# A change to a kernel

A Trainium2 kernel in raw Bass. Each change is traced through the code before it is run; then its result is given, and at the end why.

## The inputs

From the reference program:

~~~python
D_MODEL = 1024
BATCH = 1
SEQ = 1024
DEPTH = 1
DEC_BATCH = 8
DEC_SEQ = 8
PAST_LEN = 2048
PAGE_SIZE = 128
MIX_WIDTH = D_MODEL
DA_WIDTH = MIX_WIDTH // 2
DA_HEAD_DIM = 64
DA_HEADS = DA_WIDTH // (2 * DA_HEAD_DIM)
HG_WIDTH = MIX_WIDTH - DA_WIDTH
HG_EXPAND = 128
HG_HEADS = HG_WIDTH // HG_EXPAND
HG_DV = HG_WIDTH // HG_HEADS
HG_CHUNK = 64
Q_BLOCK = 128
N_GROUPS = 4
EXPERTS_PER_GROUP = 4
N_EXPERTS = N_GROUPS * EXPERTS_PER_GROUP
TOP_K_INNER = 2
EXPERT_FF = D_MODEL // 4
IN_COLS = 3 * DA_WIDTH + 4 * HG_WIDTH
EPS = 1e-6
NEG_INF = -1e30
kernel_name = "hymba_diffattn_hgrn2_hiermoe_step"
~~~

The reference program's inputs, by name, type and shape:

~~~text
x_prompt: float32 [1, 1024, 1024]
x_sample: float32 [8, 8, 1024]
cache_k: float32 [1, 160, 128, 4, 128]
cache_v: float32 [1, 160, 128, 4, 128]
state_hgrn: float32 [1, 8, 4, 128, 128]
page_table: int32 [8, 16]
norm1_w: float32 [1, 1024]
w_in: float32 [1, 1024, 3584]
q_norm_w: float32 [1, 64]
k_norm_w: float32 [1, 64]
lambda_q1: float32 [1, 64]
lambda_k1: float32 [1, 64]
lambda_q2: float32 [1, 64]
lambda_k2: float32 [1, 64]
subln_w: float32 [1, 128]
hg_lb: float32 [2, 512]
hg_norm_w: float32 [1, 128]
w_out: float32 [1, 1024, 1024]
norm2_w: float32 [1, 1024]
w_router_grp: float32 [1, 1024, 4]
b_router_grp: float32 [1, 4]
w_router_exp: float32 [1, 1024, 16]
b_router_exp: float32 [1, 16]
w_gate: float32 [1, 16, 1024, 256]
w_up: float32 [1, 16, 1024, 256]
w_down: float32 [1, 16, 256, 1024]
~~~

## The kernel

This version passes the check below. Parts that the changes do not touch are left out, as marked.

~~~python
from contextlib import ExitStack
import concourse.bass as bass
from concourse import mybir
F32 = mybir.dt.float32
F32R = mybir.dt.float32r
I32 = mybir.dt.int32
U8 = mybir.dt.uint8
ALU = mybir.AluOpType
ACT = mybir.ActivationFunctionType
AX = mybir.AxisListType
D = 1024
KD = D // 128
SEQ = 1024
NT = SEQ // 128
DB, DS = 8, 8
NS = DB * DS
TOK = SEQ + NS
TILES = NT + 1
GROUPS = [(0, 384), (384, 384), (768, 320)]
HEADS = 4
# ... lines 21 to 24 left out
NE, NG, EG = 16, 4, 4
# ... lines 26 to 28 left out
UP, DOWN = KD * 2 * FF, FC * D
# ... lines 30 to 42 left out
        self.eng, self.sem, self.n, self.turn, self.per = eng, sem, 0, 0, 0
# ... lines 44 to 54 left out
def rows(t):
    return 128 if t < NT else NS
def cols(t):
    return slice(t * 128, t * 128 + rows(t))
def build(nc, a, out):
    with ExitStack() as ctx:
        m = Named()
        sb = lambda n, s, dt=F32: ctx.enter_context(nc.sbuf_tensor(n, s, dt))
# ... lines 63 to 65 left out
        m.n1w = sb("n1w", [128, KD])
        m.n2w = sb("n2w", [128, KD])
        m.qw = sb("qw", [128, 1])
        m.kw = sb("kw", [128, 1])
        m.subw = sb("subw", [128, 1])
        m.hgw = sb("hgw", [128, 1])
# ... lines 72 to 89 stand in the diff
                norm_phase(nc, a, m)
                proj_phase(nc, a, out, m)
                attention_phase(nc, a, out, m)
            heads_and_decode_phase(nc, a, out, m)
        with ExitStack() as late:
            sb = lambda n, s, dt=F32: late.enter_context(nc.sbuf_tensor(n, s, dt))
# ... lines 96 to 102 left out
            m.expert_in = [late.enter_context(nc.semaphore(f"expert_in{r}")) for r in range(RING)]
            mix_phase(nc, a, m)
            moe_phase(nc, a, out, m)
def scope(nc, ctx):
    sb = lambda n, s, dt=F32: ctx.enter_context(nc.sbuf_tensor(n, s, dt))
    made = []
    def sem(n):
        made.append(ctx.enter_context(nc.semaphore(n)))
        return made[-1]
    sem.made = made
# ... lines 113 to 116 left out
def load_expert(sp, a, m, n):
    e, r = n % NG * EG + n // NG, n % RING
    up = m.ring[:, r * UP:r * UP + UP].rearrange("p (k f) -> p k f", k=KD)
# ... lines 120 to 128 left out
def norm_phase(nc, a, m):
    with ExitStack() as ctx:
        sb, sem = scope(nc, ctx)
# ... lines 132 to 134 left out
        xt = sb("n_xt", [128, 2, KD, 128])
# ... lines 136 to 155 left out
        block = ctx.enter_context(nc.Block())
        xp = a.x_prompt[0, :, :].rearrange("(t p) d -> t p d", p=128)
        SMALL = [(m.n1w[:, :], a.norm1_w[0, :].rearrange("(c p) -> p c", p=128)),
# ... lines 159 to 163 left out
                 (m.subw[:, :], column(a.subln_w[0, :], 128)),
                 (m.hgw[:, :], column(a.hg_norm_w[0, :], 128)),
                 (hb[:, :, :], a.hg_lb.rearrange("l (h p) -> p l h", p=128))]
        SMALL += [(lam[:, n, :], v[0, :].partition_broadcast(128)) for n, v in
                  enumerate((a.lambda_q1, a.lambda_k1, a.lambda_q2, a.lambda_k2))]
        @block.gpsimd
        def _(pool):
# ... lines 171 to 186 left out
            def rest(t, u, n):
                pool.wait_ge(rounded, t + 1)
                tok = bass.ds(t * 128, n)
                pool.tensor_tensor(m.xl[:, :, tok], xt[:, u, :, 0:n], m.xh[:, :, tok], ALU.subtract).then_inc(split, 1)
# ... lines 191 to 193 left out
            rest(NT, 0, NS)
# ... lines 195 to 197 left out
        def _(sp):
            def load(t, u, free):
                if free is not None:
                    sp.wait_ge(xs_ready, free)
                n = 128 if not isinstance(t, int) or t < NT else NS
# ... lines 203 to 206 left out
            with nc.allow_non_contiguous_dma("small weight vectors"):
                for dst, src in SMALL:
                    sp.dma_start(dst, src).then_inc(w_in, 16)
# ... lines 210 to 214 left out
        def _(act):
# ... lines 216 to 236 left out
            scale_tile(NT, 0, NS, NT // 2)
# ... lines 238 to 241 left out
        def _(pe):
# ... lines 243 to 258 left out
            transpose_tile(NT, 0, NS)
        @block.vector
        def _(dve):
# ... lines 262 to 267 left out
            step(dve.tensor_scalar(m.subw[:, :], m.subw[:, :], 1.0 - LAM_INIT, None, ALU.mult))
# ... lines 269 to 271 left out
            for n in range(2):
                step(dve.tensor_tensor(hb[:, n, :], hb[:, n, :], hm[:, :], ALU.subtract))
            step.wait()
            dve.sem_inc(small, 1)
            def evacuate(t, u, n):
# ... lines 277 to 283 left out
                dve.tensor_copy(m.xh[:, :, bass.ds(t * 128, n)], xt[:, u, :, 0:n]).then_inc(rounded, 1)
# ... lines 285 to 287 left out
            evacuate(NT, 0, NS)
            dve.wait_ge(small_exp, 2)
            step(dve.tensor_tensor(prod[:, 0, 0:1], dots[:, 1:2], dots[:, 0:1], ALU.subtract))
            step(dve.tensor_tensor(hs[:, :], hb[:, 0, :], hb[:, 1, :], ALU.add))
            step.wait()
            step(dve.tensor_scalar(m.coef[:, 1:2], prod[:, 0, 0:1], LAM_INIT, None, ALU.subtract))
# ... lines 294 to 299 left out
def proj_phase(nc, a, out, m):
# ... lines 301 to 304 left out
    with ExitStack() as ctx:
        sb, sem = scope(nc, ctx)
        w = sb("p_w", [128, 2, KD, 128])
        wh, wl = sb("p_wh", [128, 2, KD, 128], F32R), sb("p_wl", [128, 2, KD, 128], F32R)
        wv = sb("p_wv", [128, KD, 256])
        wvh, wvl = sb("p_wvh", [128, KD, 256], F32R), sb("p_wvl", [128, KD, 256], F32R)
# ... lines 311 to 317 left out
        v_stored = m.v_stored
# ... lines 319 to 321 left out
        block = ctx.enter_context(nc.Block())
        @block.sync
        def _(sp):
            with sp.Fori(0, HEADS) as t:
                for n in range(NC):
                    sp.wait_ge(w_ready, t * NC + n + 1)
                    sp.sem_inc(sp_gate, 1)
                    sp.dma_start(w[:, n, :, :], w_in_d[:, :, bass.ds(t * 128 + FIRST[n], 128)]).then_inc(w_in[n], 16)
                    if n == 1:
                        sp.wait_ge(wv_ready, t + 1)
                        sp.sem_inc(sp_gate, 1)
                        for j, c in enumerate(FIRST_V):
                            sp.dma_start(wv[:, :, j * 128:j * 128 + 128], w_in_d[:, :, bass.ds(t * 128 + c, 128)]).then_inc(wv_in, 16)
        @block.gpsimd
        def _(pool):
# ... lines 337 to 340 left out
            zi = m.zi[:, 0:SEQ, :].rearrange("h (t p) e -> h p t e", p=128)
            pool.sem_inc(v_left, 1)
            with pool.Fori(0, HEADS) as t:
                pool.wait_ge(v_read, t * TILES + TILES + 2)
                pool.sem_inc(gate, 1)
                pool.dma_start(vp[t, :, :, :], vs[:, 0:NT, 0:128]).then_inc(v_stored, 16)
                pool.dma_start(vsm[t, :, :], vs[0:NS, NT, 0:128]).then_inc(v_stored, 16)
                pool.dma_start(zi[t, :, :, :], vs[:, 0:NT, 128:256]).then_inc(v_stored, 16)
                pool.dma_start(m.zi[t, SEQ:TOK, :], vs[0:NS, NT, 128:256]).then_inc(v_stored, 16)
                pool.wait_ge(v_stored, t * 64 + 64)
                pool.sem_inc(v_left, 1)
        @block.tensor
        def _(pe):
            def project(t, n):
# ... lines 355 to 357 left out
                for k in range(KD):
                    for i, (left, right) in enumerate(((wh, m.xh), (wh, m.xl), (wl, m.xh))):
                        for g, (c0, w0) in enumerate(GROUPS):
                            ins = pe.matmul(m.ps[:, 3 * u + g, 0:w0], left[:, u, k, :], right[:, k, c0:c0 + w0],
                                            start=(k == 0 and i == 0), stop=(k == KD - 1 and i == 2))
                ins.then_inc(z_done, 1)
            def project_v(t, j):
                pe.wait_ge(v_read, t * TILES + j + (2 if j == 0 else 1))
                for k in range(KD):
                    for i, (left, right) in enumerate(((m.xh, wvh), (m.xh, wvl), (m.xl, wvh))):
                        ins = pe.matmul(m.ps[0:rows(j), 6 + j % 2, 0:256], left[:, k, cols(j)], right[:, k, :],
                                        start=(k == 0 and i == 0), stop=(k == KD - 1 and i == 2))
# ... lines 370 to 379 left out
        def _(act):
            def round_w(t, n):
                act.wait_ge(w_in[n], t * 16 + 16)
                act.wait_ge(z_done, t * NC + n + 1)
                act.activation(wh[:, n, :, :], w[:, n, :, :], ACT.Copy).then_inc(w_rounded, 1)
# ... lines 385 to 391 stand in the diff
            with act.Fori(0, HEADS) as t:
                round_w(t, 0)
                round_w(t, 1)
                act.wait_ge(wv_in, t * 32 + 32)
# ... lines 396 to 400 left out
        def _(dve):
            def rest_of_w(t, n):
                dve.wait_ge(w_rounded, t * NC + n + 1)
                dve.tensor_tensor(wl[:, n, :, :], w[:, n, :, :], wh[:, n, :, :], ALU.subtract).then_inc(w_ready, 1)
# ... lines 405 to 407 left out
            with dve.Fori(0, HEADS) as t:
# ... lines 409 to 411 left out
                dve.tensor_tensor(wvl[:, :, :], wv[:, :, :], wvh[:, :, :], ALU.subtract).then_inc(wv_ready, 1)
# ... lines 413 to 416 left out
def attention_phase(nc, a, out, m):
# ... lines 418 to 420 left out
    with ExitStack() as ctx:
        sb, sem = scope(nc, ctx)
        sq, sk, rq, rk, qT, kT = (sb(f"a_{n}", [128, TOK]) for n in ("sq", "sk", "rq", "rk", "qT", "kT"))
        v = sb("a_v", [128, NT, 128])
        kt = sb("a_kt", [128, TILES, 128])
        P = sb("a_P", [128, 2, SEQ])
        A = sb("a_A", [128, SEQ])
        AT = sb("a_AT", [128, SEQ])
        oT = sb("a_oT", [128, SEQ])
        so = sb("a_so", [128, SEQ])
        ro = sb("a_ro", [128, SEQ])
# ... lines 432 to 434 left out
        w = sb("a_w", [128, KD, 128])
        wh, wl = sb("a_wh", [128, 2, KD, 128], F32R), sb("a_wl", [128, 2, KD, 128], F32R)
        zs = sb("a_zs", [128, TOK])
# ... lines 438 to 454 left out
        head_done = sem("a_head_done")
        dve_step = sem("a_dve_step")
        old_sems, m.old_sems = m.old_sems, sem.made
        block = ctx.enter_context(nc.Block())
        flat = m.ps[:, :, :].rearrange("p b n -> p (b n)")
        @block.sync
        def _(sp):
# ... lines 462 to 465 left out
            with sp.Fori(0, HEADS) as h:
                def load_w(n):
                    sp.wait_ge(w_ready, h * NZ + n + 1)
                    sp.sem_inc(sp_gate, 1)
                    sp.dma_start(w[:, :, :], w_in_d[:, :, bass.ds(h * 128 + FIRST[n], 128)]).then_inc(w_in, 16)
# ... lines 471 to 477 left out
                sp.dma_start(ks[h, :, :], kt[0:NS, NT, :]).then_inc(stored, 16)
# ... lines 479 to 481 left out
        def _(pool):
# ... lines 483 to 486 left out
            with pool.Fori(0, HEADS) as h:
                pool.wait_ge(q_ready, h + 1)
                for mm in range(2):
                    o = m.qbd[64 * mm:64 * mm + 64, :, h, 8 * mm:8 * mm + 8]
                    i = qT[64 * mm:64 * mm + 64, SEQ:TOK].rearrange("p (b t) -> p b t", b=DB)
# ... lines 492 to 494 left out
                pool.tensor_copy(m.kS[:, h, :], kT[:, SEQ:TOK]).then_inc(saved, 1)
                pool.wait_ge(saved, h * 3 + 3 + 1)
                for n in range(NZ):
                    pool.wait_ge(z_read, h * UNITS + 3 * n + 3 + 1)
                    pool.sem_inc(pool_gate, 1)
# ... lines 500 to 505 stand in the diff
                for (c0, w0), b in zip(GROUPS, banks):
                    last = pe.matmul(m.ps[:, b, 0:w0], m.halves[:, :], s[:, c0:c0 + w0], start=True, stop=True)
                last.then_inc(meaned[n], 1)
            def prepare(h):
                if not (isinstance(h, int) and h == 0):
                    pe.wait_ge(exp_done, h * 16)
                for n, sn in enumerate((sq, sk)):
                    pe.wait_ge(squared[n], h + 1)
                    mean(n, sn, (3 * n, 3 * n + 1, 3 * n + 2))
            def head(h, prepare_next):
                pe.wait_ge(k_ready, h + 1)
                for t in range(TILES):
                    last = pe.transpose(m.ps[0:rows(t), 3 + t // 4, t % 4 * 128:t % 4 * 128 + 128],
                                        kT[:, cols(t)], m.ident[:, :])
                last.then_inc(kt_done, 1)
                pe.wait_ge(kt_ready, h + 1)
                def project(q):
                    if q == 0:
                        pe.wait_ge(o_read, h + 1)
                    n, (c0, w0) = q // 3, GROUPS[q % 3]
# ... lines 526 to 528 left out
                    for k in range(KD):
                        for j, (left, right) in enumerate(((wh, m.xh), (wh, m.xl), (wl, m.xh))):
                            ins = pe.matmul(m.ps[:, 7, 0:w0], left[:, n % 2, k, :], right[:, k, c0:c0 + w0],
                                            start=(k == 0 and j == 0), stop=(k == KD - 1 and j == 2))
                    ins.then_inc(z_done, 1)
                def score(i):
                    L = (i + 1) * 128
                    for mm in range(2):
                        if i:
                            pe.wait_ge(exp_done, h * 16 + 2 * i - 1 + mm)
                        for c in range(0, L, 512):
                            w0 = min(512, L - c)
                            last = pe.matmul(m.ps[:, 2 * mm + c // 512, 0:w0],
                                             qT[64 * mm:64 * mm + 64, i * 128:i * 128 + 128],
                                             kT[64 * mm:64 * mm + 64, c:c + w0], start=True, stop=True)
# ... lines 544 to 576 left out
        @block.scalar
        def _(act):
            act.sem_inc(o_read, 1)
            act.sem_inc(o_squared, 1)
            act.sem_inc(z_read, 1)
# ... lines 582 to 588 stand in the diff
                    act.wait_ge(meaned[n], h + 1)
                    for (c0, w0), b in zip(GROUPS, banks):
                        last = act.activation(rr[:, c0:c0 + w0], m.ps[:, b, 0:w0], ACT.Ln, bias=m.eps[:, :])
                    last.then_inc(ms_read[n], 1)
                    act.wait_ge(ms_read[n], h + 1)
                    act.activation(rr[:, :], rr[:, :], ACT.Exp, scale=-0.5).then_inc(r_ready[n], 1)
            def head(h, last):
# ... lines 596 to 598 left out
                def read_unit(q):
                    if q % 3 == 0:
                        act.wait_ge(z_left, h * NZ + q // 3 + 1)
                    c0, w0 = GROUPS[q % 3]
                    act.wait_ge(z_done, h * UNITS + q + 1)
                    act.activation(zs[:, c0:c0 + w0], m.ps[:, 7, 0:w0], ACT.Copy).then_inc(z_read, 1)
                def read_o(g):
                    act.wait_ge(av_done, h * NT + 4 * g + 4)
                    act.activation(oT[:, g * 512:g * 512 + 512], m.ps[:, 6, :], ACT.Copy)
                    return act.activation(so[:, g * 512:g * 512 + 512], m.ps[:, 6, :], ACT.Square)
                round_w(0)
                def exps(i):
                    L = (i + 1) * 128
# ... lines 612 to 616 left out
                for i in range(NT):
                    act.wait_ge(at_done, h * NT + i + 1 + 1)
                    L = (i + 1) * 128
# ... lines 620 to 627 left out
                    if i == 3:
                        act.wait_ge(head_done, h + 1)
# ... lines 630 to 637 left out
                for g in range(2):
                    ins = act.activation(ro[:, g * 512:g * 512 + 512], m.ps[:, 6 + g, :], ACT.Ln, bias=m.eps[:, :])
                ins.then_inc(o_read, 1)
                act.wait_ge(o_read, h + 1 + 1)
                act.activation(ro[:, :], ro[:, :], ACT.Exp, scale=-0.5).then_inc(ro_ready, 1)
# ... lines 643 to 646 left out
            head(HEADS - 1, True)
        @block.vector
        def _(dve):
            step = Steps(dve, dve_step)
# ... lines 651 to 657 stand in the diff
                dve.wait_ge(r_ready[1], h + 1)
                dve.scalar_tensor_tensor(kT[:, :], zk, m.kw[:, :], rk[:, :], ALU.mult, ALU.mult).then_inc(k_ready, 1)
            def head(h, prepare_next):
                dve.wait_ge(stored, h * 32 + 1)
# ... lines 662 to 664 left out
                dve.tensor_copy(kt[0:NS, NT, :], m.ps[0:NS, 5, 0:128]).then_inc(kt_ready, 1)
                def maxes(i):
                    L = (i + 1) * 128
# ... lines 668 to 674 left out
                def rest_of_w(n):
                    dve.wait_ge(w_rounded, h * NZ + n + 1)
                    dve.tensor_tensor(wl[:, n % 2, :, :], w[:, :, :], wh[:, n % 2, :, :], ALU.subtract).then_inc(w_ready, 1)
                maxes(0)
                rest_of_w(0)
                for i in range(NT):
                    L = (i + 1) * 128
# ... lines 682 to 690 left out
                                             ALU.mult, ALU.add).then_inc(a_ready, 1)
                    if i + 1 < NT:
                        maxes(i + 1)
                    if i in (1, 3):
# ... lines 695 to 701 stand in the diff
                step.begin(h, 42)
                head(h, lambda: prepare(h + 1))
                step.end(HEADS - 1)
            head(HEADS - 1, lambda: None)
def heads_and_decode_phase(nc, a, out, m):
    W = SEQ // 2
    WS = W + NS
    UT = W // 128
    UNITS = 2 * HEADS
    BLOCK = 32
# ... lines 712 to 718 stand in the diff
        z = {n: sb(f"h_z{n}", [128, WS]) for n in "fqg"}
        si, ti, xi, sh, gt = (sb(f"h_{n}", [128, BLOCK], I32) for n in ("si", "ti", "xi", "sh", "gt"))
        mask = sb("h_mask", [128, BLOCKED, BLOCK], U8)
        diag = sb("h_diag", [128, BLOCK])
        keep = sb("h_keep", [128, WS])
        tiny = sb("h_tiny", [128, 1])
        sn, b, bk, oT, so, q, kk = (sb(f"h_{n}", [128, WS]) for n in ("sn", "b", "bk", "oT", "so", "q", "kk"))
# ... lines 726 to 735 left out
        vblk = sb("h_vblk", [NS, DB, 128])
# ... lines 737 to 752 left out
        K = sb("d_K", [128, KR, PG, 512])
        V = sb("d_V", [128, VR, PG, 512])
# ... lines 755 to 773 left out
        k_in = [sem(f"d_k_in{n}") for n in range(KR)]
        dv_in = [sem(f"d_v_in{n}") for n in range(VR)]
# ... lines 776 to 784 left out
        qd = nc.dram_tensor("qd", (DB, 128, HEADS * 32), F32, kind="Internal").ap()
        qd_out = sem("d_qd_out")
        block = ctx.enter_context(nc.Block())
# ... lines 788 to 792 left out
        def wide(n):
            return WS if n % 2 else W
# ... lines 795 to 798 left out
        def rounds(n):
            return ((0, W), (W, NS)) if n % 2 else ((0, W),)
# ... lines 801 to 803 left out
            even = ("ket0",), ("mean0", "mean1"), ("u", "out0")
            keys_in, last_means, states_in = odd if n % 2 else even
            turns += [(n, name) for name in keys_in if n < UNITS]
            turns += [(n - 1, name) for name in last_means if n]
            turns += [(n, name) for name in states_in if n < UNITS]
# ... lines 809 to 815 stand in the diff
            c = 1 << lv
            wd = wide(n) if lv < SAMPLE_LEVELS else W
            x = t[:, 0:wd].rearrange("p (n two c) -> p n two c", two=2, c=c)
            return x[:, :, 0, :], x[:, :, 1, :], x[:, :, 0, c - 1:c].to_broadcast([128, wd // (2 * c), c])
        def level_cols(i):
            return i % 3 * (UT + 1) * BLOCK
        def load_z(eng, n, name, place):
            h, c0 = n // 2, n % 2 * W
            eng.dma_start(z[name][:, 0:wide(n)], m.zT[place, h, :, c0:c0 + wide(n)]).then_inc(z_in[name], 16)
        def load_v(eng, n):
            h, u = n // 2, n % 2
            zi = m.zi[h, u * W:u * W + W, :].rearrange("(t p) e -> p t e", p=128)
            eng.dma_start(v[:, u, 0:UT, :], zi).then_inc(v_in[u], 16)
            if u:
                eng.dma_start(v[0:NS, u, UT, :], m.zi[h, SEQ:TOK, :]).then_inc(v_in[u], 16)
        def load_states(eng, h):
            for n in range(DB):
                eng.dma_start(vblk[n * DS:n * DS + DS, n, :], m.zi[h, SEQ + n * DS:SEQ + n * DS + DS, :]).then_inc(vblk_in, 16)
            eng.dma_start(Ss[:, :, :], a.state_hgrn[0, :, h, :, :].rearrange("b k v -> k b v")).then_inc(s_in, 16)
        @block.sync
        def _(sp):
# ... lines 837 to 847 left out
            def load_keys(g):
                pages = pages_of[g] = page_numbers(g)
                if g >= KR:
                    sp.wait_ge(kt_ready, g - KR + 1)
                for j, page in enumerate(pages):
                    sp.dma_start(K[:, g % KR, j, :], kc[page, :, :]).then_inc(k_in[g % KR], 16)
            def load_values(g):
                pages = pages_of.pop(g)
                if g >= VR:
                    sp.wait_ge(group_done, g - VR + 1)
                for j, page in enumerate(pages):
                    sp.dma_start(V[:, g % VR, j, :], vc[page, :, :]).then_inc(dv_in[g % VR], 16)
# ... lines 860 to 869 left out
            def next_keys(n, i):
                g = (n + 1) * NPG + KR + i
                if g < DB * NPG:
                    load_keys(g)
            def next_values(n, i):
                g = n * NPG + VR + i
                if g < DB * NPG:
                    load_values(g)
            for g in range(KR):
                load_keys(g)
            sp.dma_start(qd.rearrange("n p m -> p n m"), m.qbd[:, :, :, :].rearrange("p n h t -> p n (h t)")).then_inc(qd_out, 16)
            load_keys(KR)
# ... lines 882 to 886 left out
            for g in range(VR):
                load_values(g)
            for g in range(KR + 1, NPG + KR):
# ... lines 890 to 903 left out
        def _(pool):
# ... lines 905 to 917 left out
            pool.memset(keep[:, 0:W].rearrange("p (n c) -> p n c", c=128)[:, :, 0:1], 0.0).then_inc(pool_step, 1)
            pool.memset(keep[:, W:WS].rearrange("p (n c) -> p n c", c=DS)[:, :, 0:1], 0.0).then_inc(pool_step, 1)
# ... lines 920 to 933 left out
            for n in range(UNITS):
                u, w = n % 2, wide(n)
# ... lines 936 to 947 left out
        def _(pe):
            def strips(n, i, left, right, some):
                c0 = level_cols(i)
                for t in range(some):
                    for s in range(4 if t < UT else 2):
                        c = slice(t * 128 + s * BLOCK, t * 128 + s * BLOCK + BLOCK)
                        ins = pe.matmul(m.ps[BLOCK * s:BLOCK * s + BLOCK, LEV, c0 + t * BLOCK:c0 + t * BLOCK + BLOCK],
# ... lines 955 to 984 left out
            def turn_keys(n):
# ... lines 986 to 991 left out
                if n % 2:
                    pe.wait_ge(o_read, before(n))
                    pe.transpose(m.ps[0:NS, turn_bank(n, "ket1"), 0:128], sn[:, W:WS], m.ident[:, :]).then_inc(ket_done, 1)
# ... lines 995 to 1004 left out
            def sample_states(n):
# ... lines 1006 to 1009 left out
                for g in range(2):
                    pe.matmul(m.ps[:, turn_bank(n, f"us{g}"), :], ket[0:NS, UT, :],
                              vblk[:, 4 * g:4 * g + 4, :].rearrange("p b e -> p (b e)"), start=True, stop=True).then_inc(us_done, 1)
            def output(n):
# ... lines 1014 to 1027 left out
                if u:
                    p = m.ps[:, turn_bank(n, "out1"), :]
                    for i in range(DB):
                        pe.matmul(p[:, i * DS:i * DS + DS], Ss[:, i, :], qe[:, u, W + i * DS:W + i * DS + DS],
                                  start=(i == 0), stop=False, skip_group_check=True)
                    pe.matmul(p[:, 0:NS], v[0:NS, u, UT, :], AT[0:NS, UT, 0:NS], start=False, stop=True,
                              skip_group_check=True).then_inc(o_done, 1)
            def mean(n):
                for i, (c, w) in enumerate(rounds(n)):
# ... lines 1037 to 1040 left out
            def score(n):
# ... lines 1042 to 1053 left out
                for h in range(HEADS):
                    ins = pe.matmul(m.ps[32 * h:32 * h + 32, NEW, 0:DS], m.qbd[:, n, h, :],
                                    m.kS[:, h, n * DS:n * DS + DS], start=True, stop=True)
# ... lines 1057 to 1065 left out
            def values(n, g):
                i = n * NPG + g
                pe.wait_ge(pt_ready, i + 1)
                pe.wait_ge(dv_in[i % VR], (i // VR + 1) * PG * 16)
                if g == 0:
                    pe.wait_ge(new_read, n + 1)
                for j in range(PG):
                    for h in range(HEADS):
                        ins = pe.matmul(m.ps[32 * h:32 * h + 32, NEW, 384:512], PT[:, i % 2, j * 128 + 32 * h:j * 128 + 32 * h + 32],
                                        V[:, i % VR, j, h * 128:h * 128 + 128],
# ... lines 1076 to 1109 left out
            pe.matmul(m.ps[:, S0, 0:HEADS * NS], m.ones[:, :], P[:, 0:HEADS * NS], start=True, stop=True).then_inc(d_meaned, 1)
        @block.scalar
        def _(act):
            def gates(n):
                w = wide(n)
# ... lines 1115 to 1127 left out
            def logs(n):
                w, h = wide(n), n // 2
# ... lines 1130 to 1137 left out
            def decays(n):
                u, w = n % 2, wide(n)
# ... lines 1140 to 1146 left out
                bp = b[:, 0:W].rearrange("p (n c) -> p n c", c=128)[:, :, 127:128]
                act.activation(eB[:, u, 0:UT].unsqueeze(2), bp, ACT.Exp)
                if u:
                    bs = b[:, W:WS].rearrange("p (n c) -> p n c", c=DS)[:, :, DS - 1:DS]
# ... lines 1151 to 1160 left out
            def level_exps(n, first, last):
                for lv in range(first, last):
                    wd = wide(n) if lv < SAMPLE_LEVELS else W
# ... lines 1164 to 1166 left out
            def turned_keys(n):
# ... lines 1168 to 1173 left out
                if n % 2:
                    act.wait_ge(ket_done, before(n) + 2)
                    act.activation(ket[0:NS, UT, :], m.ps[0:NS, turn_bank(n, "ket1"), 0:128], ACT.Copy).then_inc(ket_read, 1)
            def assemble(n):
# ... lines 1178 to 1186 left out
                for s in range(4):
                    some = tiles(n) if s < 2 else UT
                    c = slice(s * BLOCK, s * BLOCK + BLOCK)
                    ins = act.activation(AT[c, 0:some, c], ATc[c, 0:some, :], ACT.Copy)
                ins.then_inc(at_ready, 1)
            def squares(n):
                if n:
                    act.wait_ge(normed, n)
                for i, (c, w) in enumerate(rounds(n)):
                    act.wait_ge(o_done, before(n) + i + 1)
                    p = m.ps[:, turn_bank(n, f"out{i}"), 0:w]
                    act.activation(oT[:, c:c + w], p, ACT.Copy)
# ... lines 1199 to 1209 left out
            def norm(n):
                for i, (c, w) in enumerate(rounds(n)):
# ... lines 1212 to 1214 left out
                w = wide(n)
# ... lines 1216 to 1267 left out
            w = HEADS * NS
            act.wait_ge(o_ready, DB)
            act.activation(P[:, 0:w], m.kS[:, :, :].rearrange("p h t -> p (h t)"), ACT.Square).then_inc(o_squared, 1)
# ... lines 1271 to 1276 left out
        def _(dve):
            step = Steps(dve, dve_step)
            def queries(n):
                w = wide(n)
                dve.wait_ge(sig["q"], n + 1)
                dve.tensor_tensor(q[:, 0:w], q[:, 0:w], z["q"][:, 0:w], ALU.mult).then_inc(q_ready, 1)
            def cumulate(n):
                w = wide(n)
# ... lines 1285 to 1288 left out
            def with_keys(n):
                w = wide(n)
                dve.wait_ge(b_ready, n + 1)
                dve.wait_ge(lnk_ready, n + 1)
                dve.tensor_tensor(bk[:, 0:w], b[:, 0:w], bk[:, 0:w], ALU.subtract).then_inc(bk_ready, 1)
                dve.wait_ge(bk_ready, n + 1)
                dve.wait_ge(kk_ready, n + 1)
                for c0, c1, c in ((0, W, 128), (W, WS, DS))[0:1 + n % 2]:
                    ends = b[:, c0:c1].rearrange("p (n c) -> p n c", c=c)[:, :, c - 1:c].to_broadcast([128, (c1 - c0) // c, c])
                    ins = dve.tensor_tensor(sn[:, c0:c1].rearrange("p (n c) -> p n c", c=c), ends,
                                            bk[:, c0:c1].rearrange("p (n c) -> p n c", c=c), ALU.subtract)
                ins.then_inc(kd_sub, 1)
            def subs(n, lv):
# ... lines 1302 to 1306 left out
                dve.tensor_tensor(xe, br, ke, ALU.subtract)
                dve.tensor_tensor(xo, bo, br, ALU.subtract).then_inc(sub_done, 1)
# ... lines 1309 to 1347 left out
            def finish(n):
                w = wide(n)
                dve.wait_ge(ro_ready, n + 1)
                dve.scalar_tensor_tensor(oT[:, 0:w], oT[:, 0:w], m.hgw[:, :], so[:, 0:w], ALU.mult, ALU.mult).then_inc(normed, 1)
                dve.wait_ge(normed, n + 1)
                dve.wait_ge(g_ready, n + 1)
                dve.tensor_tensor(gate_of(n), oT[:, 0:w], gate_of(n), ALU.mult).then_inc(gated, 1)
            def keys(n, g):
                i = n * NPG + g
                dve.wait_ge(k_in[i % KR], (i // KR + 1) * PG * 16)
                if g == 0 and n:
                    dve.wait_ge(scored, n)
                kv = K[:, i % KR, :, :].rearrange("p j (c k) -> p c j k", k=32)
# ... lines 1361 to 1381 left out
            def picked_out(n):
                dve.wait_ge(picked, n + 1)
                dve.tensor_copy(m.kS[:, :, n * DS:n * DS + DS], OT.rearrange("p (h t) -> p h t", h=HEADS)).then_inc(o_ready, 1)
# ... lines 1385 to 1447 left out
                    subs(n + 1, 6)
                    keys(n + 1, 3)
            collect(UNITS - 1)
            picked_out(UNITS - 1)
# ... lines 1452 to 1458 stand in the diff
        sb, sem = scope(nc, ctx)
        WS = 4
        wst = m.ring[:, UP:2 * UP].rearrange("p (c n) -> p c n", c=WS)
        woh, wol = sb("m_woh", [128, KD, D], F32R), sb("m_wol", [128, KD, D], F32R)
        mh, ml = sb("m_mh", [128, 2, KD, 128], F32R), sb("m_ml", [128, 2, KD, 128], F32R)
        xT = m.ring[:, RING * UP + 2 * DOWN:RING * UP + 3 * DOWN].rearrange("p (u k n) -> p u k n", u=2, k=KD)
        wr = sb("m_wr", [128, KD, NR])
# ... lines 1466 to 1476 left out
        before = sb("m_before", [128, 128])
# ... lines 1478 to 1493 left out
        over = sb("m_over", [1, SLOTS, NE])
        ef = sb("m_ef", [1, SLOTS])
        third = sb("m_third", [1, SLOTS], I32)
        wo_in = [sem(f"m_wo_in{c}") for c in range(WS)]
# ... lines 1498 to 1503 stand in the diff
            "mixed", "h_ready", "squared", "hs_ready", "transposed", "evacuated", "routed", "logits"))
        act_step, dve_step, pool_step = sem("m_act_step"), sem("m_dve_step"), sem("m_pool_step")
        shifted, exp_done, v_diff, exp2_done = (sem(f"m_{n}") for n in ("shifted", "exp_done", "v_diff", "exp2_done"))
        hn_stored = [sem("m_hn_stored0"), sem("m_hn_stored1")]
        y_stored, spare_stored = [sem("m_y_stored0"), sem("m_y_stored1")], sem("m_spare_stored")
        sel_ready, counted, placed, listed = (sem(f"m_{n}") for n in ("sel_ready", "counted", "placed", "listed"))
        block = ctx.enter_context(nc.Block())
# ... lines 1511 to 1515 left out
        def _(sp):
# ... lines 1517 to 1520 left out
            def store(t):
# ... lines 1522 to 1524 left out
                if t == 0:
                    for c in (TOK, TOK + 128):
# ... lines 1527 to 1529 left out
            for k in range(KD):
# ... lines 1531 to 1542 left out
            sp.wait_ge(w_split, KD)
# ... lines 1544 to 1555 left out
        def _(pool):
            step = Steps(pool, pool_step)
            def do(ins):
                step(ins)
                step.wait()
            def split_mix(t):
                u, n = t % 2, rows(t)
# ... lines 1563 to 1571 stand in the diff
            for e in range(EG):
                do(pool.memset(place[:, :, e:e + 1], float(EG - e)))
            do(pool.memset(before[:, :], 0.0))
            do(pool.affine_select(out=before[:, :], in_=before[:, :], compare_op=ALU.is_ge, fill=1.0,
                                  base=0, pattern=[[-1, 128]], channel_multiplier=1))
            do(pool.memset(valid[:, :], 1.0))
            do(pool.memset(valid[NS:128, NT:TILES], 0.0))
# ... lines 1579 to 1582 left out
            do(pool.iota(nobody[:, :, :], [[0, (SLOTS + 1) // 2], [128, 2]], base=TOK + 1, channel_multiplier=1,
# ... lines 1584 to 1587 left out
            for j in range(TOP):
                do(pool.memset(value[NS:128, j, NT, 0:1], 0.0))
            for t in range(2, TILES):
                split_mix(t)
        POOL_ALL = EG + 7 + 2 * TOP + 4 - 1
        @block.tensor
        def _(pe):
            def project(t):
# ... lines 1596 to 1602 stand in the diff
                        if t == 0 and b == 0:
                            pe.wait_ge(w_split, k + 1)
                        for i, (left, right) in enumerate(((mh, woh), (mh, wol), (ml, woh))):
                            ins = pe.matmul(m.ps[0:n, 2 * u + b, :], left[:, u, k, 0:n], right[:, k, b * 512:b * 512 + 512],
                                            start=(k == 0 and i == 0), stop=(k == KD - 1 and i == 2))
                    ins.then_inc(mixed, 1)
            def route(t):
# ... lines 1610 to 1624 left out
                for k in range(KD):
                    ins = pe.matmul(m.ps[0:n, 6 + u, 0:NR], xT[:, u, k, 0:n], wr[:, k, :],
                                    start=(k == 0), stop=(k == KD - 1))
# ... lines 1628 to 1642 left out
            for t in range(TILES):
                if t + 1 < TILES:
                    project(t + 1)
                route(t)
            count()
# ... lines 1648 to 1653 stand in the diff
                act.activation(woh[:, k, :], wst[:, k % WS, :], ACT.Copy).then_inc(w_rounded, 1)
            step = Steps(act, act_step)
            for t in range(TILES):
                u, n = t % 2, rows(t)
# ... lines 1658 to 1673 left out
        def _(dve):
            step = Steps(dve, dve_step)
            def add_x(t):
                u, n = t % 2, rows(t)
                dve.wait_ge(x_in[u], (t // 2 + 1) * 16)
                for b in range(2):
                    dve.wait_ge(mixed, 2 * t + b + 1)
                    c = slice(b * 512, b * 512 + 512)
                    dve.tensor_tensor(xb[0:n, u, c], m.ps[0:n, 2 * u + b, :], xb[0:n, u, c], ALU.add).then_inc(h_ready, 1)
            for k in range(KD):
                dve.wait_ge(w_rounded, k + 1)
                dve.tensor_tensor(wol[:, k, :], wst[:, k % WS, :], woh[:, k, :], ALU.subtract).then_inc(w_split, 1)
# ... lines 1686 to 1701 left out
            wide = lambda x: x[:, :].unsqueeze(2).to_broadcast([128, TILES, EG])
# ... lines 1703 to 1705 left out
            def first_max(oh, x, mx):
                do(dve.tensor_reduce(mx[:, :], x, AX.X, ALU.max))
                do(dve.tensor_tensor(oh[:, :, :], x, wide(mx), ALU.is_equal))
                do(dve.tensor_tensor(oh[:, :, :], oh[:, :, :], place[:, :, :], ALU.mult))
                do(dve.tensor_reduce(tm[:, :], oh[:, :, :], AX.X, ALU.max))
                do(dve.tensor_tensor(oh[:, :, :], place[:, :, :], wide(tm), ALU.is_equal))
            G = LG[:, :, 0:NG]
            first_max(ohg, G, gm)
            do(dve.tensor_tensor(t4[:, :, :], G, wide(gm), ALU.subtract))
# ... lines 1715 to 1724 left out
            do(dve.tensor_tensor(w2[:, :], v2[:, :], v1[:, :], ALU.subtract))
# ... lines 1726 to 1731 left out
            for j, w in enumerate((w1, w2)):
# ... lines 1733 to 1748 left out
            do(dve.tensor_tensor(base[:, :], cumf[:, :], tl[:, :], ALU.subtract))
# ... lines 1750 to 1753 left out
            for n, s in enumerate((sel1, sel2)):
# ... lines 1755 to 1779 left out
            do(dve.tensor_scalar(m.slot_from[:, :], m.ps[:, 2, 0:SLOTS], 1.0, 0.0, ALU.subtract, ALU.max))
# ... lines 1781 to 1783 left out
            do(dve.scalar_tensor_tensor(m.slot_to[:, :], empty[:, :], 1.0, someone[:, :], ALU.subtract, ALU.add))
            do(dve.tensor_copy(m.slot_w[:, :], m.ps[:, 2, SLOTS:2 * SLOTS]))
def moe_phase(nc, a, out, m):
    XR = 4
    ALWAYS = TOP * TOK // 128
    with ExitStack() as ctx:
        sb, sem = scope(nc, ctx)
        up_w = m.ring[:, 0:RING * UP].rearrange("p (r k f) -> p r k f", r=RING, k=KD)
# ... lines 1792 to 1794 left out
        xgT = sb("e_xgT", [128, 2, KD, 128])
# ... lines 1796 to 1806 left out
        block = ctx.enter_context(nc.Block())
        @block.sync
        def _(sp):
# ... lines 1810 to 1825 left out
            sp.dma_start(out.y_sample.rearrange("b t d -> (b t) d"), m.y_rows[SEQ:TOK, :]).then_inc(y_stored, 16)
            sp.wait_ge(y_stored, 16 * (NT // 2 + 1))
        @block.gpsimd
        def _(pool):
            def gather(i):
                if i >= XR:
                    pool.wait_ge(x_turned, i - XR + 1)
                pool.indirect_dma_start(xg[:, i % XR, :], None, m.hn_rows,
                                        bass.IndirectOffsetOnAxis(ap=m.slot_from[:, i:i + 1], axis=0)).then_inc(x_in[i % XR], 16)
            def scatter(i):
# ... lines 1836 to 1839 left out
                pool.indirect_dma_start(m.y_rows, bass.IndirectOffsetOnAxis(ap=m.slot_to[:, i:i + 1], axis=0),
# ... lines 1841 to 1848 left out
        def _(pe):
            used = pe.value_load(m.cum[0:1, NE - 1:NE], min_val=0, max_val=SLOTS)
            def turn_x(i):
# ... lines 1852 to 1854 left out
                def full():
                    for k in range(KD):
# ... lines 1857 to 1870 left out
            def up(i):
# ... lines 1872 to 1876 left out
                def full():
                    for k in range(KD):
                        ins = pe.matmul(m.ps[:, 2 + u, :], xgT[:, u, k, :], up_k[:, bass.ds(r * KD + k, 1), :].squeeze(1),
                                        start=(k == 0), stop=(k == KD - 1))
# ... lines 1881 to 1884 left out
            def down(i):
# ... lines 1886 to 1899 left out
                def full():
                    for b in range(2):
                        for f in range(FC):
                            ins = pe.matmul(m.ps[:, 6 + b, :], hT[:, u, f * 128:f * 128 + 128],
                                            down_w[:, bass.ds(r * FC + f, 1), b * 512:b * 512 + 512].squeeze(1),
# ... lines 1905 to 1967 left out
_OUTS = [("y_prompt", (1, SEQ, D)), ("y_sample", (DB, DS, D)), ("k_prompt", (1, 1, SEQ, HEADS, 128)),
         ("v_prompt", (1, 1, SEQ, HEADS, 128)), ("hgrn_prompt", (1, 1, HEADS, 128, 128)),
         ("k_sample", (1, DB, DS, HEADS, 128)), ("v_sample", (1, DB, DS, HEADS, 128)),
         ("hgrn_sample", (1, DB, HEADS, 128, 128))]
def kernel(**inputs):
# ... lines 1973 to 1977 left out
    for name in _INS:
        x = _np.ascontiguousarray(inputs[name])
        arrays[f"in_{name}"] = x
        a.__dict__[name] = nc.dram_tensor(f"in_{name}", x.shape, mybir.dt.from_np(x.dtype), kind="ExternalInput").ap()
    for name, shape in _OUTS:
        out.__dict__[name] = nc.dram_tensor(f"out_{name}", shape, F32, kind="ExternalOutput").ap()
# ... lines 1984 to 1986 left out
~~~

## The check

Each version is built for the chip and then run in the instruction-level simulator with its race detector on. The run must end, and the outputs must be finite and agree with the reference within bounds. A version can fail by a data race, a semaphore race, a deadlock, NaN or inf, wrong values, a read of memory that it has not written, or a refusal by the build. The simulator fills memory that was never written with NaN and refuses most reads of bytes that still belong to an earlier tile.

## Change 1, to the kernel above

~~~diff
--- before.py
+++ after.py
@@ -72,18 +72,21 @@
         m.coef = sb("coef", [128, 2])
         m.lb = sb("lb", [128, HEADS])
         m.lb1 = sb("lb1", [128, HEADS])
-        m.mixT = sb("mixT", [128, KD, TOK])
+        m.mixH = sb("mixH", [128, HEADS, TOK])
+        m.mixS = sb("mixS", [128, HEADS, NS])
+        m.mix_rows = nc.dram_tensor("mix_rows", (HEADS, 128, SEQ), F32, kind="Internal").ap()
         m.hn_rows = nc.dram_tensor("hn_rows", (TOK, D), F32, kind="Internal").ap()
         m.y_rows = nc.dram_tensor("y_rows", (TOK + 256, D), F32, kind="Internal").ap()
         m.zT = nc.dram_tensor("zT", (3, HEADS, 128, TOK), F32, kind="Internal").ap()
         m.zi = nc.dram_tensor("zi", (HEADS, TOK, 128), F32, kind="Internal").ap()
         m.ps = ctx.enter_context(nc.psum_tensor("ps", [128, 8, 512], F32))
-        m.z_stored, m.v_stored = (ctx.enter_context(nc.semaphore(n)) for n in ("z_stored", "v_stored"))
+        m.z_stored, m.v_stored, m.mix_stored = (ctx.enter_context(nc.semaphore(n)) for n in ("z_stored", "v_stored", "mix_stored"))
         with ExitStack() as middle:
             m.qbd = middle.enter_context(nc.sbuf_tensor("qbd", [128, DB, HEADS, 32], F32))
             m.kS = middle.enter_context(nc.sbuf_tensor("kS", [128, HEADS, NS], F32))
             with ExitStack() as early:
                 m.xh = early.enter_context(nc.sbuf_tensor("xh", [128, KD, TOK], F32R))
+                m.mixA = early.enter_context(nc.sbuf_tensor("mixA", [128, HEADS, TOK], F32))
                 m.halves = early.enter_context(nc.sbuf_tensor("halves", [128, 128], F32))
                 m.causal = early.enter_context(nc.sbuf_tensor("causal", [128, 128], F32))
                 m.xl = early.enter_context(nc.sbuf_tensor("xl", [128, KD, TOK], F32R))
@@ -385,7 +388,7 @@
             def read(t, n):
                 act.wait_ge(z_done, t * NC + n + 3)
                 for g, (c0, w0) in enumerate(GROUPS):
-                    dst = m.mixT[:, bass.ds(t + HEADS * n, 1), c0:c0 + w0].squeeze(1)
+                    dst = (m.mixA, m.mixH)[n][:, bass.ds(t, 1), c0:c0 + w0].squeeze(1)
                     ins = act.activation(dst, m.ps[:, 3 * n + g, 0:w0], ACT.Copy)
                 ins.then_inc(z_read, 1)
             act.sem_inc(z_read, 2)
@@ -500,6 +503,9 @@
                     pool.dma_start(m.zT[n, h, :, :], zs[:, :]).then_inc(m.z_stored, 16)
                     pool.wait_ge(m.z_stored, h * NZ * 16 + n * 16 + 16)
                     pool.sem_inc(z_left, 1)
+                pool.wait_ge(head_done, h + 1 + 1)
+                pool.dma_start(m.mix_rows[h, :, :], m.mixA[:, h, 0:SEQ]).then_inc(m.mix_stored, 16)
+            pool.wait_ge(m.mix_stored, HEADS * 16)
         @block.tensor
         def _(pe):
             def mean(n, s, banks):
@@ -582,7 +588,7 @@
             load_ln_exp(nc, act)
             def squares(h):
                 for n, s in enumerate((sq, sk)):
-                    z = m.mixT[:, bass.ds(h + HEADS * n, 1), :].squeeze(1)
+                    z = (m.mixA, m.mixH)[n][:, bass.ds(h, 1), :].squeeze(1)
                     act.activation(s[:, :], z, ACT.Square).then_inc(squared[n], 1)
             def norms(h):
                 for n, (rr, banks) in enumerate(((rq, (0, 1, 2)), (rk, (3, 4, 5)))):
@@ -651,7 +657,7 @@
             dve.sem_inc(head_done, 1)
             dve.sem_inc(w_ready, 1)
             def prepare(h):
-                zq, zk = (m.mixT[:, bass.ds(h + HEADS * n, 1), :].squeeze(1) for n in range(2))
+                zq, zk = (mix[:, bass.ds(h, 1), :].squeeze(1) for mix in (m.mixA, m.mixH))
                 dve.wait_ge(r_ready[0], h + 1)
                 dve.wait_ge(saved, h * 3 + 1)
                 dve.scalar_tensor_tensor(qT[:, :], zq, m.qw[:, :], rq[:, :], ALU.mult, ALU.mult).then_inc(q_ready, 1)
@@ -695,7 +701,7 @@
                         rest_of_w(1 + i // 2)
                 prepare_next()
                 dve.wait_ge(ro_ready, h + 1)
-                dve.scalar_tensor_tensor(m.mixT[:, h, 0:SEQ], oT[:, :], m.subw[:, :], ro[:, :],
+                dve.scalar_tensor_tensor(m.mixA[:, h, 0:SEQ], oT[:, :], m.subw[:, :], ro[:, :],
                                          ALU.mult, ALU.mult).then_inc(head_done, 1)
             prepare(0)
             with dve.Fori(0, HEADS - 1) as h:
@@ -712,7 +718,7 @@
     BLOCKED = 5
     LEV, TURN, S0, NEW = 0, 1, 3, 7
     KEYS = PAGES * PAGE
-    KR, VR = 2, 3
+    KR, VR = 3, 4
     assert UNITS == DB
     with ExitStack() as ctx:
         sb, sem = scope(nc, ctx)
@@ -809,7 +815,7 @@
         def turn_bank(n, name):
             return TURN + turns.index((n, name)) % 2
         def gate_of(n):
-            return m.mixT[:, n // 2 + HEADS, n % 2 * W:n % 2 * W + wide(n)]
+            return m.mixH[:, n // 2, n % 2 * W:n % 2 * W + wide(n)]
         def unit_cols(t):
             return slice(t * 128, t * 128 + (128 if t < UT else NS))
         def halves(t, lv, n):
@@ -1452,7 +1458,7 @@
             finish(UNITS - 1)
             dve.wait_ge(d_ready, 1)
             ro = P[:, HEADS * NS:2 * HEADS * NS].rearrange("p (h t) -> p h t", h=HEADS)
-            dve.scalar_tensor_tensor(m.mixT[:, 0:HEADS, SEQ:TOK], m.kS[:, :, :], m.subw[:, :], ro, ALU.mult, ALU.mult)
+            dve.scalar_tensor_tensor(m.mixS[:, :, :], m.kS[:, :, :], m.subw[:, :], ro, ALU.mult, ALU.mult)
 def mix_phase(nc, a, m):
     NR = NG + NE
     with ExitStack() as ctx:
@@ -1498,6 +1504,7 @@
         wr_in = sem("m_wr_in")
         x_in = [sem("m_x_in0"), sem("m_x_in1")]
         gate = sem("m_gate")
+        mixA, mix_in = sb("m_mixA", [128, HEADS, SEQ]), sem("m_mix_in")
         w_rounded, w_split, mix_rounded, mix_split = (sem(f"m_{n}") for n in (
             "w_rounded", "w_split", "mix_rounded", "mix_split"))
         mixed, h_ready, squared, hs_ready, transposed, evacuated, routed, logits = (sem(f"m_{n}") for n in (
@@ -1563,9 +1570,15 @@
                 if t >= 2:
                     pool.wait_ge(mixed, 2 * (t - 1))
                     pool.sem_inc(gate, 1)
-                pool.tensor_copy(mh[:, u, :, 0:n], m.mixT[:, :, cols(t)]).then_inc(mix_rounded, 1)
-                pool.wait_ge(mix_rounded, t + 1)
-                pool.tensor_tensor(ml[:, u, :, 0:n], m.mixT[:, :, cols(t)], mh[:, u, :, 0:n], ALU.subtract).then_inc(mix_split, 1)
+                o, g = mixA[:, :, cols(t)] if t < NT else m.mixS[:, :, :], m.mixH[:, :, cols(t)]
+                ho, hg = mh[:, u, 0:HEADS, 0:n], mh[:, u, HEADS:KD, 0:n]
+                pool.tensor_copy(hg, g).then_inc(mix_rounded, 1)
+                if t in (0, 2):
+                    pool.wait_ge(mix_in, 16 + t // 2 * 16)
+                pool.tensor_copy(ho, o).then_inc(mix_rounded, 1)
+                pool.wait_ge(mix_rounded, 2 * t + 2)
+                pool.tensor_tensor(ml[:, u, HEADS:KD, 0:n], g, hg, ALU.subtract).then_inc(mix_split, 1)
+                pool.tensor_tensor(ml[:, u, 0:HEADS, 0:n], o, ho, ALU.subtract).then_inc(mix_split, 1)
             split_mix(0)
             split_mix(1)
             do(pool.memset(LG[:, :, :], 0.0))
@@ -1596,7 +1609,7 @@
                 u, n = t % 2, rows(t)
                 for b in range(2):
                     if b == 0:
-                        pe.wait_ge(mix_split, t + 1)
+                        pe.wait_ge(mix_split, 2 * t + 2)
                     if t >= 2:
                         pe.wait_ge(h_ready, 2 * (t - 2) + b + 1)
                     for k in range(KD):
@@ -1648,6 +1661,8 @@
             list_rows()
         @block.scalar
         def _(act):
+            for c in (slice(0, 256), slice(256, SEQ)):
+                act.dma_start(mixA[:, :, c], m.mix_rows[:, :, c].rearrange("h p n -> p h n")).then_inc(mix_in, 16)
             load_ln_exp(nc, act)
             for k in range(KD):
                 act.wait_ge(wo_in[k % WS], (k // WS + 1) * 16)
~~~

### Trace

1. The hunks in order:
   - Allocations: `m.mixT` becomes `mixH` [128,4,1088] and `mixS` [128,4,64], plus an early-scope `mixA` [128,4,1088], a DRAM `mix_rows` and a semaphore `mix_stored`.
   - `read` in the projection: the destination is `(m.mixA, m.mixH)[n]`.
   - Attention pool: a store of each head to `mix_rows`, and a final wait.
   - Attention `squares`, `prepare` and the final multiply: renamed sources and destination.
   - Decode: `KR, VR = 3, 4`.
   - `gate_of`: now on `mixH`.
   - Last decode multiply: now into `mixS`.
   - Mix phase: a new `mixA` [128,4,1024] and semaphore `mix_in`.
   - `split_mix`: four Pool operations, with `mix_rounded` and `mix_split` rising by 2 per tile.
   - `project`: waits for `2 * t + 2`.
   - ACT: two DMAs into the new `mixA`.

2. Space. `mixT` took 8*1088*4 = 34816 bytes per partition. `mixH` plus `mixS` take 17408 + 1024 = 18432. In the early scope `mixA` adds 17408, so growth there is 1024. In decode the saving is 16384; each extra K or V slot is PG*512*4 bytes, which is 8192 with PG = 4, so two slots spend exactly the saving. PG = 4 fits the printed `keys(n + 1, 3)`, but its definition is left out. In the mix phase 18432 + 16384 = 34816, equal to before. Does the early growth overflow? The printed attention tensors, `xh`, `xl` and the printed outer ones come to 199936 bytes: 69632 for `xh` and `xl`, 88320 for the attention tiles, 41984 for the rest. The usable size is about 212992. Hidden allocations prevent a complete total, and nothing printed exceeds the space.

3. Who writes the renamed buffers? `read(t, 0)` fills `mixA[:, t, :]` and `read(t, 1)` fills `mixH[:, t, :]` in three column groups, 0:384, 384:768 and 768:1088, for t = 0..3. `squares` and `prepare` read precisely those names: q from `mixA`, k from `mixH`. Head h finally overwrites `m.mixA[:, h, 0:SEQ]`. In decode, `gate_of(n)` covers columns 0:512 for even n and 512:1088 for odd n of head n//2, which is the old area `n // 2 + HEADS`. These renames are consistent.

4. The new store. Is head h complete when it is read? DVE begins with `dve.sem_inc(head_done, 1)`, and each head adds one on its final multiply. The pool waits for `h + 1 + 1`: 2 for h = 0, 3 for h = 1, 5 for h = 3. Each is reached only by that head's multiply. Could this wait form a cycle? Before its multiply, head h calls `prepare(h + 1)`, which needs `saved >= 3h + 4`. The pool has passed `pool.wait_ge(saved, h * 3 + 3 + 1)` earlier in the same trip, and its three `z_left` increments too. Head 3 prepares nothing. No cycle appears.

5. Does `mixA` survive until its reads finish? The last pool instruction waits for `m.mix_stored` at HEADS*16 = 64, which is every increment of all four stores. A partial mixture cannot reach the full total, so the scope cannot close over an unfinished read, and the DRAM rows are complete before the mix phase.

6. Decode rings. With NPG = 4, `load_keys(g)` for g = 0, 1, 2 needs no wait; g = 3 waits for `kt_ready >= 1`; g = 4, 5, 6 wait for 2, 3, 4. `next_keys(0, 0)` gives g = 7 and waits for 5. The old constants gave the same wait values at the same calls. `next_values(0, 0)` gives g = 4 and waits for `group_done >= 1`, again unchanged. `load_values(0..3)` pops pages entered by `load_keys(0..3)`, so the dictionary holds them. At the end, `next_keys(6, 0)` gives g = 31 and `next_values(6, 3)` gives 31; later ones are skipped. Consumers index by `i % KR` and `i % VR` with matching quotients. The register cost of page numbers is left out.

7. `split_mix` arithmetic. For t = 0 both copies bring `mix_rounded` to 2, the waited value; for t = 4 it is 10; for t = 8 it is 18. `mix_split` follows, and `project(t)` waits for the same 2, 10 and 18. Slot reuse at t = 2 waits for `mixed >= 2`, which is tile 0's two halves. For t = 8 the first half comes from `mixS`, with n = 64, and shapes [128,4,64] agree. Operands are SBUF and legal for GpSimd.

8. The load of the new `mixA`. ACT issues, with nothing between:
   `for c in (slice(0, 256), slice(256, SEQ)):` and `act.dma_start(mixA[:, :, c], ...).then_inc(mix_in, 16)`.
   The first moves 128*4*256*4 = 512 KiB, the second 1.5 MiB. The pool has `if t in (0, 2): pool.wait_ge(mix_in, 16 + t // 2 * 16)`: 16 at t = 0 and 32 at t = 2. At 32 every increment is in, so t = 2 onward is covered. What does 16 at t = 0 show?

9. Both transfers may be in flight, and both feed the single `mix_in`. The Trainium skill's page on DMA says the 16 is collected from engines that finish independently, and that with two DMAs sharing a semaphore the later one's early completions can fill the count. For instance, 15 increments of the first plus 1 of the second make 16, while one engine's share of columns 0:256 is still absent.

10. Does issue from one queue close this? The same page says completion is not FIFO per issuing engine, and that DMAs across the 16 engines have no order. A strongly ordered increment orders writes within its own SDMA engine, not across engines. No wait on ACT stands between the two starts, and neither pool wait delays the second DMA. The wait for 16 is therefore satisfiable by different increments. Neighbouring mix-phase loads use one semaphore per slot, as in `x_in[u]` and `wo_in[k % WS]`; this one does not.

11. Consequence: `pool.tensor_copy(ho, o)` for t = 0 reads `mixA[:, :, 0:128]`, and t = 1 reads 128:256 with no further wait, so stale or unwritten bytes are also possible. That depends on timing; the ambiguous wait exists on every schedule.

12. Weighing: the renames, head stores, ring rotation and doubled counts close. The partial wait on `mix_in` does not close, and it is the first printed fault. The forecast is a semaphore race at the wait for 16, with an unordered read of `mixA` as its consequence, should the detector name that instead.

Verdict before the run: it fails with a semaphore race (chance of passing: 8 in 100).

### Result

The version failed with a semaphore race.

~~~text
SemaphoreRace: Pool (I-9557) waits for semaphore $114 m_mix_in >= 16, which can be met by Activation (I-10332) (incremented it to 16) and also by Activation (I-10333) (incremented it to 32): on hardware the wait may pass after either.
~~~

## Trying a fix

Steps 9 and 10 found it: m_mix_in is `mix_in`, Activation I-10332 and I-10333 are the two loads of `mixA`, and Pool I-9557 waits for 16 at t = 0. Each load needs its own semaphore, which keeps the early start on columns 0:256.

~~~diff
--- before.py
+++ after.py
@@ -1505,5 +1505,5 @@
         x_in = [sem("m_x_in0"), sem("m_x_in1")]
         gate = sem("m_gate")
-        mixA, mix_in = sb("m_mixA", [128, HEADS, SEQ]), sem("m_mix_in")
+        mixA, mix_in = sb("m_mixA", [128, HEADS, SEQ]), [sem("m_mix_in0"), sem("m_mix_in1")]
         w_rounded, w_split, mix_rounded, mix_split = (sem(f"m_{n}") for n in (
             "w_rounded", "w_split", "mix_rounded", "mix_split"))
@@ -1575,5 +1575,5 @@
                 pool.tensor_copy(hg, g).then_inc(mix_rounded, 1)
                 if t in (0, 2):
-                    pool.wait_ge(mix_in, 16 + t // 2 * 16)
+                    pool.wait_ge(mix_in[t // 2], 16)
                 pool.tensor_copy(ho, o).then_inc(mix_rounded, 1)
                 pool.wait_ge(mix_rounded, 2 * t + 2)
@@ -1662,6 +1662,6 @@
         @block.scalar
         def _(act):
-            for c in (slice(0, 256), slice(256, SEQ)):
-                act.dma_start(mixA[:, :, c], m.mix_rows[:, :, c].rearrange("h p n -> p h n")).then_inc(mix_in, 16)
+            for i, c in enumerate((slice(0, 256), slice(256, SEQ))):
+                act.dma_start(mixA[:, :, c], m.mix_rows[:, :, c].rearrange("h p n -> p h n")).then_inc(mix_in[i], 16)
             load_ln_exp(nc, act)
             for k in range(KD):
~~~

Each semaphore now has one DMA behind it, so 16 means all of that load. Tiles 0 and 1 read columns 0:256 behind `mix_in[0]`; tiles 2 to 7 follow the wait on `mix_in[1]` in Pool order, and tile 8 reads `mixS`. The price is one more semaphore, with the total partly unprinted. A later fault hidden by this one, in the left-out parts of the mix phase, is the other risk; both look small. Chance of passing: 88 in 100.

The patched version passed the check.

The passed check confirms that one semaphore per load removes the race in the simulator and that the register, semaphore and space totals suffice; the patched version was not run on a chip. The patch cures the fault: the early start of tiles 0 and 1 on columns 0:256 stays, and the only price is one more semaphore. The printed code shows no other wait of this kind to mend.

## Why change 1 failed

The Trainium skill's page on DMA bandwidth and descriptors gives the rule: two DMAs in flight on one semaphore can fill each other's count. Before the change no load stood here: `mixT` stayed in SBUF, and `split_mix` read it in place. A chip could be harmed too: the page reports stale reads on trn2 from this sharing, so `pool.tensor_copy(ho, o)` could read columns not yet loaded (not run here).

The trace in hindsight. Steps 8 to 10 decided it, and they hold. Step 2 is false in "the printed attention tensors, `xh`, `xl` and the printed outer ones come to 199936 bytes": the 41984 in that sum is 120 too low, since it leaves out the printed small vectors (`n1w`, `n2w`, `qw`, `kw`, `subw`, `hgw`, `coef`, `lb`, `lb1`). The total is 200056, still below 212992. Step 2's PG = 4 and its space total, and step 6's register cost, rested on left-out lines; the patched version, with the same buffers and rings, shows that the space and the registers suffice, though it does not print PG.

To carry over. When several DMAs share one semaphore and a consumer waits for less than their full total, check whether another transfer still in flight can supply part of that count.
